# A change to a kernel

A Trainium2 kernel in raw Bass. Each change is traced through the code before it is run; then its result is given, and at the end why.

## The inputs

From the reference program:

~~~python
D_MODEL = 1024
BATCH = 1
SEQ = 256
DEPTH = 2
CHUNK = 64
Q_BLOCK = 128
HEAD_DIM = 64
EPS = 1e-6
ROPE_THETA = 500000.0
ROPE_DIMS = HEAD_DIM // 4
A_HEADS = 4
A_VDIM = 2 * HEAD_DIM
B_HEADS = 8
B_LEFT_CHUNKS = 8
B_BAND = (B_LEFT_CHUNKS + 1) * CHUNK
REL_CLIP = 128
C_HEADS = 8
BRANCH_WIDTH = 512
N_BRANCH = 3
PEER_HEADS = 8
N_KEYS = 128
N_EXPERTS = N_KEYS * N_KEYS
PEER_QDIM = 256
PEER_HALF = PEER_QDIM // 2
PEER_TOPK = 16
PEER_TOKEN_BLOCK = 128
A_QK_W = A_HEADS * 2 * HEAD_DIM
A_V_W = A_HEADS * A_VDIM
B_W = B_HEADS * HEAD_DIM
C_W = C_HEADS * HEAD_DIM
GATE_W = N_BRANCH * D_MODEL
SPLIT_SIZES = (A_QK_W, A_QK_W, A_V_W, B_W, B_W, B_W, C_W, C_W, C_W, GATE_W)
SPLIT_POINTS = tuple(int(v) for v in np.cumsum(SPLIT_SIZES)[:-1])
IN_COLS = sum(SPLIT_SIZES)
kernel_name = 'hybrid_diff_band_stickbreak_peer'
_drawn_inputs = setup_inputs
def setup_inputs(seed: int = 0) -> dict:
    key = jax.random.key(seed)
    ks = jax.random.split(key, 20)
    nrm = lambda k, shape, sc: jax.random.normal(k, shape, jnp.float32) * sc
    gain = lambda k, shape: 1.0 + 0.02 * jax.random.normal(k, shape, jnp.float32)
    return {
        'x': nrm(ks[0], (BATCH, SEQ, D_MODEL), 1.0),
        'norm1_g': gain(ks[1], (DEPTH, D_MODEL)),
        'w_in': nrm(ks[2], (DEPTH, D_MODEL, IN_COLS), D_MODEL ** -0.5),
        'a_qnorm_g': gain(ks[3], (DEPTH, HEAD_DIM)),
        'a_knorm_g': gain(ks[4], (DEPTH, HEAD_DIM)),
        'lam_q1': nrm(ks[5], (DEPTH, HEAD_DIM), 0.1),
        'lam_k1': nrm(ks[6], (DEPTH, HEAD_DIM), 0.1),
        'lam_q2': nrm(ks[7], (DEPTH, HEAD_DIM), 0.1),
        'lam_k2': nrm(ks[8], (DEPTH, HEAD_DIM), 0.1),
        'a_subln_g': gain(ks[9], (DEPTH, A_VDIM)),
        'b_qnorm_g': gain(ks[10], (DEPTH, HEAD_DIM)),
        'b_knorm_g': gain(ks[11], (DEPTH, HEAD_DIM)),
        'b_rel_bias': nrm(ks[12], (DEPTH, B_HEADS, 2 * REL_CLIP + 1), 0.1),
        'w_branch': nrm(ks[13], (DEPTH, N_BRANCH, BRANCH_WIDTH, D_MODEL), BRANCH_WIDTH ** -0.5),
        'w_out': nrm(ks[14], (DEPTH, D_MODEL, D_MODEL), D_MODEL ** -0.5),
        'norm2_g': gain(ks[15], (DEPTH, D_MODEL)),
        'peer_wq': nrm(ks[16], (DEPTH, D_MODEL, PEER_HEADS * PEER_QDIM), D_MODEL ** -0.5),
        'peer_subkeys': nrm(ks[17], (DEPTH, 2, PEER_HEADS, N_KEYS, PEER_HALF), PEER_HALF ** -0.5),
        'peer_u': nrm(ks[18], (DEPTH, N_EXPERTS, D_MODEL), D_MODEL ** -0.5),
        'peer_v': nrm(ks[19], (DEPTH, N_EXPERTS, D_MODEL), PEER_HEADS ** -0.5),
    }
def setup_inputs(seed=0):
    import zlib
    import numpy as np
    out = dict(_drawn_inputs(seed))
    spreads = {}
    factors = {'b_qnorm_g': 4.161, 'b_knorm_g': 4.197}
    for name, (base, spread) in spreads.items():
        noise = np.random.default_rng([zlib.crc32(name.encode()), seed]).standard_normal(out[name].shape)
        drawn = base * np.exp(spread * noise) if base else spread * noise
        out[name] = __import__('jax').numpy.asarray(drawn.astype(out[name].dtype))
    for name, factor in factors.items():
        out[name] = (out[name] * factor).astype(out[name].dtype)
    return out
~~~

## The kernel

This version passes the check below. Parts that the changes do not touch are left out, as marked.

~~~python
import math
from contextlib import ExitStack
import numpy as np
import concourse.bass as bass
from concourse import mybir
D, T, LAYERS = 1024, 256, 2
P = 128
TT = T // P
KC = D // P
HD = 64
A_HEADS, B_HEADS, C_HEADS = 4, 8, 8
PEER_HEADS, KEYS, TOPK = 8, 128, 16
REL = 128
SLOTS, SLOT = 4, 1024
N_QKV, N_GATE, N_BR, N_OUT, N_WQ = 36, 24, 12, 8, 16
N_STREAM = N_QKV + N_GATE + N_BR + N_OUT + N_WQ
PAIRS = KEYS // 2
EARLY = 18
FILL = 32
KEPT = FILL + EARLY
LATE = PAIRS - KEPT
N_EARLY = 2 * EARLY
N_LAYER = N_STREAM + 4 * PAIRS
N_POOL = N_EARLY + 2
N_DVE = N_LAYER - N_POOL
N_FILL = N_STREAM - 2
N_LATE = N_FILL + 2 * FILL
N_V = N_LATE + 4 * LATE
GROUPS = T // 4
ROUNDS = N_LAYER // SLOTS
N_USED = 27 + 12 + 6 + 8
UP_ORDER = (2, 1, 0)
EPS = 1e-6
SCALE = HD ** -0.5
NEG = -1e30
C_N1, C_N2, C_SUB, C_LAMI, C_OML, C_COS, C_SIN = 0, 8, 16, 17, 18, 19, 35
C_GAIN, C_LAM = 51, 307
N_PAR = 563
TOK, VV, QKT, GATE, YT, MRG, BIAS, SCR = 0, 6144, 9216, 15360, 21504, 24576, 26624, 28672
ROPE, LAMW, PAR, MASKS = MRG, MRG + 256, SCR + 3072, SCR + 3072 + 608
SRING, PTR, YSQ, YAN, UPT = 0, 1536, 2560, 3584, 4608
PQT, SSB, CAND, EQ, TOPV, TOPI, TOPF, BV, BEST_D = (
    0, 4096, 9216, 11264, 13312, 13824, 14336, 14848, 16384)
class Signal:
    def __init__(self, sem, per_layer, start=0):
        self.sem, self.per_layer, self.start = sem, per_layer, start
    def at(self, layer, n):
        return layer * self.per_layer + (self.start + n)
class Count:
    def __init__(self):
        self.n = 0
    def one(self, ins):
        self.n += 1
def build(nc, x_in, stream, w_u, w_v, subk, params, bias_in, out):
    F = mybir.dt.float32
    FR = mybir.dt.float32r
    U32 = mybir.dt.uint32
    BF = mybir.dt.bfloat16
    ALU = mybir.AluOpType
    ACT = mybir.ActivationFunctionType
    AX = mybir.AxisListType
    ctx = ExitStack()
    with ctx:
        def sb(name, shape, dt=F):
            return ctx.enter_context(nc.sbuf_tensor(name, shape, dt))
        def sem(name):
            return ctx.enter_context(nc.semaphore(name))
        def overlay(*tensors):
            with ExitStack() as region:
                return [region.enter_context(nc.sbuf_tensor(n, shape, dt)) for n, shape, dt in tensors]
# ... lines 71 to 79 left out
        ya_rs = sb("ya_rs", [P, 2, 4])
        lam = sb("lam", [P, 8])
        gsum = sb("gsum", [P, 8])
        ginv = sb("ginv", [P, 8])
        raw = sb("raw", [P, SLOTS, SLOT])
        w_hi = sb("w_hi", [P, SLOTS, SLOT], FR)
        w_lo = sb("w_lo", [P, SLOTS, SLOT], FR)
        hT_hi = sb("hT_hi", [P, KC, T], FR)
        hT_lo = sb("hT_lo", [P, KC, T], FR)
        hot = overlay(("hot_0", [P, 2, 4, KEYS], F), ("hot_1", [P, 2, 4, KEYS], F))
        wgt_hi, wgt_lo = overlay(("wgt_hi", [P, 2, 512], FR), ("wgt_lo", [P, 2, 512], FR))
        sb("hot_or_wgt", [P, 2 * 2 * 4 * KEYS])
        x = sb("x", [P, TT, D])
        route, = overlay(("route", [P, 3, T], F))
        act_h = sb("act_h", [P, 2, 512])
        _, m_hi, m_lo = overlay(("at_tok", [P, TOK + 8], F), ("m_hi", [P, KC, T], FR), ("m_lo", [P, KC, T], FR))
        _, y_hi, y_lo = overlay(("at_qkt", [P, QKT], F), ("y_hi", [P, 3, 4, T], FR), ("y_lo", [P, 3, 4, T], FR))
        arena = sb("arena", [P, KEYS * T])
        ps = ctx.enter_context(nc.psum_tensor("ps", [P, 8, 512], F))
        def view(off, *shape):
            n = int(np.prod(shape))
            v = arena[:, off:off + n]
            names = "abcd"[:len(shape)]
            if len(shape) == 1:
                return v
            spec = f"p ({' '.join(names)}) -> p {' '.join(names)}"
            return v.rearrange(spec, **dict(zip(names, shape)))
# ... lines 107 to 140 left out
        G = view(0, KEYS, T)
# ... lines 142 to 149 left out
        hi_ready = Signal(sem("hi_ready"), N_LAYER, SLOTS)
        w_ready = Signal(sem("w_ready"), N_DVE, SLOTS)
        early_ready = Signal(sem("early_ready"), N_POOL)
# ... lines 153 to 219 left out
        route_ready = Signal(sem("route_ready"), 2)
        hot_ready = Signal(sem("hot_ready"), GROUPS)
# ... lines 222 to 228 left out
        dve_chain, act_chain, pool_chain = sem("dve_chain"), sem("act_chain"), sem("pool_chain")
        dve_loop = sem("dve_loop")
        seen_sp, seen_dve, seen_pool, seen_pe = sem("seen_sp"), sem("seen_dve"), sem("seen_pool"), sem("seen_pe")
        stored = sem("stored")
        M_CT, M_G0, M_CZ, M_G4, M_ABT, M_G8 = 18, 22, 26, 32, 36, 44
        def proj_bank(m):
            if m >= M_G8:
                return (1, 1, 0, 1)[m - M_G8]
            return m % 8 if m < 18 else (m - 18) % 4
        def gate_m(g):
            return (M_G0, M_G4, M_G8)[g // 4] + g % 4
# ... lines 240 to 254 left out
        SCORE_BANK = (2, 6)
        GATE_STEPS = (0, 1, 2, 3, 7, 8, 11, 12)
        def by_head(i):
            return (i % 8) // 4, i % 4
        def fill_key(pair):
            return KEYS - N_EARLY - 2 * (pair + 1)
        def c_heads(c):
            if c < 2:
                return 1, c, [c + 2 * j for j in range(4)]
            par_, g = (c - 2) % 2, (c - 2) // 2
            return 0, par_, [par_ + 4 * g, par_ + 4 * g + 2]
        block = ctx.enter_context(nc.Block())
        @block.sync
        def _(sp):
            sp.dma_start(x[:], x_in).then_inc(x_loaded, 16)
            def load(layer, n, slot, source, signal=w_ready):
                sp.wait_ge(signal.sem, signal.at(layer, n))
                sp.sem_inc(seen_sp, 1)
                sp.dma_start(raw[:, slot, :], source).then_inc(w_loaded[slot].sem, 16)
            with sp.Fori(0, LAYERS) as layer:
                with sp.Fori(0, N_STREAM // SLOTS) as r:
                    for k in range(SLOTS):
                        load(layer, r * SLOTS + (k + 1 - SLOTS), k,
                             stream[bass.ds(layer * N_STREAM + (r * SLOTS + k), 1), :, :].rearrange(
                                 "a p n -> p (a n)"))
                def load_u(j, n, slot, signal=w_ready):
                    load(layer, n, slot, w_u[bass.ds(layer * KEYS + j, 1), :, :].rearrange("a p n -> p (a n)"), signal)
                def load_v(j, n, slot):
                    load(layer, n, slot, w_v[bass.ds(layer, 1), :, bass.ds(j, 1), :].rearrange(
                        "a p b n -> p (a b n)"))
                for i in range(SLOTS):
                    load_u(KEYS - N_EARLY + i, N_STREAM + i + 1 - SLOTS, i)
                with sp.Fori(1, N_EARLY // SLOTS) as r:
                    for i in range(SLOTS):
                        load_u(r * SLOTS + (KEYS - N_EARLY + i), r * SLOTS + (i + 1 - SLOTS), i, early_ready)
                for n in range(2 * FILL):
                    if n < SLOTS + 2:
                        load_u(fill_key(n // 2) + n % 2, N_EARLY + n + 1 - SLOTS, n % SLOTS, early_ready)
                    else:
                        load_u(fill_key(n // 2) + n % 2, N_FILL + n + 1 - SLOTS, n % SLOTS)
                for i in range(SLOTS):
                    load_u(i, N_LATE + i + 1 - SLOTS, i)
                for e in range(2):
                    load_v(e, N_LATE + 1 + e, e)
                with sp.Fori(1, LATE - 1) as p:
                    for e in range(2):
                        load_u(p * 2 + (2 + e), p * 4 + (N_LATE - 1 + e), 2 + e)
                    for e in range(2):
                        load_v(p * 2 + e, p * 4 + (N_LATE + 1 + e), e)
                for e in range(2):
                    load_v(2 * LATE - 2 + e, N_V - 5 + e, 2 + e)
# ... lines 306 to 312 left out
        def _(pool):
            own = Count()
            def fill(t, value):
                own.one(nc.gpsimd.memset(t, value).then_inc(pool_chain, 1))
            fill(ident[:], 0.0)
            fill(blockmask[:], 0.0)
            fill(half_neg[:], -0.5)
            pool.wait_ge(pool_chain, own.n)
            own.one(nc.gpsimd.affine_select(out=ident[:], in_=ident[:], compare_op=ALU.not_equal, fill=1.0,
                                              base=0, pattern=[[-1, P]], channel_multiplier=1).then_inc(pool_chain, 1))
            own.one(nc.gpsimd.memset(blockmask[0:64, P + 64:2 * P], NEG).then_inc(pool_chain, 1))
            own.one(nc.gpsimd.iota(iota[:], pattern=[[1, P]], base=0, channel_multiplier=0,
                                     allow_small_or_imprecise_dtypes=True).then_inc(pool_chain, 1))
            pool.wait_ge(pool_chain, own.n)
            pool.sem_inc(constants, 1)
            pool.wait_ge(pool_chain, own.n)
            pool.sem_clear(pool_chain)
            own.n = 0
            with pool.Fori(0, LAYERS) as layer:
                pool.wait_ge(layer_done.sem, layer_done.at(layer, 0))
                pool.sem_inc(seen_pool, 1)
                def inverse_root(dst, src, count, wait_for, n, ready):
                    pool.wait_ge(wait_for.sem, wait_for.at(layer, n))
                    pool.sem_inc(seen_pool, 1)
                    own.one(nc.gpsimd.tensor_scalar(dst, src, 1.0 / count, EPS, ALU.mult, ALU.add).then_inc(pool_chain, 1))
                    pool.wait_ge(pool_chain, own.n)
                    nc.gpsimd.tensor_tensor(dst, dst, half_neg[:, 0:dst.shape[-1]], ALU.pow
                                            ).then_inc(ready.sem, 1)
                for t in range(TT):
                    inverse_root(rstd[:, t:t + 1], ssq[:, t:t + 1], D, squared, t + 1, rstd_ready)
                for mask in (ones, strict, below):
                    own.one(nc.gpsimd.memset(mask, 1.0).then_inc(pool_chain, 1))
                pool.wait_ge(pool_chain, own.n)
                own.one(nc.gpsimd.affine_select(out=strict, in_=strict, compare_op=ALU.is_gt, fill=0.0, base=0,
                                                pattern=[[1, P]], channel_multiplier=-1).then_inc(pool_chain, 1))
                nc.gpsimd.affine_select(out=below, in_=below, compare_op=ALU.is_gt, fill=0.0, base=0,
                                        pattern=[[-1, P]], channel_multiplier=1).then_inc(masks_ready.sem, 1)
                pool.wait_ge(bias_loaded.sem, bias_loaded.at(layer, 16))
                pool.sem_inc(seen_pool, 1)
                nc.gpsimd.tensor_tensor(bias[:], bias[:],
                                        blockmask[:].unsqueeze(1).broadcast_to([P, B_HEADS, 2 * P]),
                                        ALU.add).then_inc(bias_ready.sem, 1)
                def mask_keeps():
                    for i in range(2):
                        pool.wait_ge(logs_summed.sem, logs_summed.at(layer, i + 1))
                        pool.sem_inc(seen_pool, 1)
                        if i == 0:
                            pool.wait_ge(masks_ready.sem, masks_ready.at(layer, 1))
                            pool.sem_inc(seen_pool, 1)
                            blocks = ce[:, 0:2, :].rearrange("p a (h q) -> p (a h) q", q=P)
# ... lines 363 to 368 left out
                                                strict.unsqueeze(1).broadcast_to([P, blocks.shape[1], P]), ALU.mult
                                                ).then_inc(keep_ready.sem, 1)
                for i in range(8):
                    inverse_root(qk_rs[:, i, :], qk_ss[:, i, :], HD, ss_ready, i + 1, qkrs_ready)
                mask_keeps()
                for t in range(TT):
                    inverse_root(ya_rs[:, t, :], ya_ss[:, t, :], P, ya_ssr, t + 1, ya_rsr)
                for t in range(TT):
                    inverse_root(rstd[:, t:t + 1], ssq[:, t:t + 1], D, squared, TT + t + 1, rstd_ready)
                with pool.Fori(0, N_EARLY // SLOTS) as r:
                    for i in range(SLOTS):
                        pool.wait_ge(hi_ready.sem, hi_ready.at(layer, r * SLOTS + (N_STREAM + i + 1)))
                        pool.sem_inc(seen_pool, 1)
                        nc.gpsimd.tensor_tensor(w_lo[:, i, :], raw[:, i, :], w_hi[:, i, :].bitcast(F), ALU.subtract
                                                ).then_inc(early_ready.sem, 1)
                for e in range(2):
                    pool.wait_ge(hi_ready.sem, hi_ready.at(layer, N_STREAM + N_EARLY + e + 1))
                    pool.sem_inc(seen_pool, 1)
                    nc.gpsimd.tensor_tensor(w_lo[:, e, :], raw[:, e, :], w_hi[:, e, :].bitcast(F), ALU.subtract
                                            ).then_inc(early_ready.sem, 1)
                pool.wait_ge(pool_chain, own.n)
                pool.sem_clear(pool_chain)
                own.n = 0
        @block.tensor
        def _(pe):
            mm = nc.tensor.matmul
            for s in (h_mm, v_mm, g_mm):
                pe.sem_inc(s.sem, s.start)
            def product(out_, left, right, start, stop, group=False):
                mm(out_, left[0], right[0], start=start, stop=False, skip_group_check=group)
                mm(out_, left[0], right[1], start=False, stop=False, skip_group_check=group)
                return mm(out_, left[1], right[0], start=False, stop=stop, skip_group_check=group)
            pe.wait_ge(constants, 1)
            def transposes(dst, src, count):
                for q in range(count):
                    last = nc.tensor.transpose(dst[:, q * P:(q + 1) * P], src[:, q * P:(q + 1) * P], ident[:])
                return last
            with pe.Fori(0, LAYERS) as layer:
                def norm_transposes(which):
                    for n in range(4):
                        t, half = n // 2, n % 2
                        if half == 0:
                            pe.wait_ge(xs_ready.sem, xs_ready.at(layer, 2 * which + t + 1))
                        transposes(ps[:, n, :], xs[:, t, half * 512:(half + 1) * 512], 4
                                   ).then_inc(normT_mm.sem, 1)
                def by_token(lhs, bank, n0, signal, first_wait, lhs_wait=lambda k: None):
                    for k in range(4):
                        pe.wait_ge(w_ready.sem, w_ready.at(layer, n0 + k + 1))
                        lhs_wait(k)
                        for t in range(TT):
# ... lines 419 to 429 left out
                def by_feature(bank, n0, signal, parts=(0, 1)):
                    for c2 in parts:
                        pe.wait_ge(w_ready.sem, w_ready.at(layer, n0 + c2 + 1))
                        for kc in range(KC):
                            last = product(ps[:, bank, c2 * T:(c2 + 1) * T],
                                           [w[:, (n0 + c2) % SLOTS, kc * P:(kc + 1) * P] for w in (w_hi, w_lo)],
                                           [h[:, kc, :] for h in (hT_hi, hT_lo)], start=(kc == 0), stop=(kc == KC - 1))
                        last.then_inc((w_used if c2 == 0 else signal).sem, 1)
# ... lines 438 to 440 left out
                    def bank_free(t):
                        if 2 * cb + t >= 8:
                            pe.wait_ge(proj_ev.sem, proj_ev.at(layer, 2 * cb + t - 7))
                    by_token((hT_hi, hT_lo), lambda t: proj_bank(2 * cb + t), 4 * cb, proj_mm, bank_free)
                def feature_tile(m, ten, t):
                    transposes(ps[:, proj_bank(m), :], tok[:, ten, t, :], 4).then_inc(proj_mm.sem, 1)
# ... lines 447 to 449 left out
                def gate_tiles(g0):
                    for g in range(g0, g0 + 4):
                        pe.wait_ge(proj_ev.sem, proj_ev.at(layer, gate_m(g) - 3))
                        by_feature(proj_bank(gate_m(g)), N_QKV + 2 * g, proj_mm)
# ... lines 454 to 493 left out
                def score(i):
                    t, ch = by_head(i)
                    q_, k_ = (0, 1) if i < 8 else (2, 3)
                    for c in range(2):
                        rows = slice(64 * c, 64 * c + 64)
                        last = mm(ps[:, SCORE_BANK[i % 2] + c, 0:(t + 1) * P],
                                  qkT[rows, q_, ch, t * P:(t + 1) * P], qkT[rows, k_, ch, 0:(t + 1) * P],
                                  start=True, stop=True)
                    last.then_inc(score_mm.sem, 1)
                def prob_transposes(i):
                    t, _ = by_head(i)
                    pe.wait_ge(prob_ready.sem, prob_ready.at(layer, i + 1))
                    if i >= 2:
                        pe.wait_ge(probT_ready.sem, probT_ready.at(layer, i - 1))
                    elif i == 0:
                        pe.wait_ge(yc_ready.sem, yc_ready.at(layer, 2))
                    for c in range(1 if i < 8 else 2):
                        last = transposes(ps[:, 4 + i % 2, c * (t + 1) * P:(c + 1) * (t + 1) * P],
                                          sring[:, i % 3, c, :], t + 1)
                    last.then_inc(probT_mm.sem, 1)
# ... lines 514 to 569 left out
                for c in range(2):
                    by_token((m_hi, m_lo), lambda t: 4 + 2 * c + t, N_STREAM - N_WQ - N_OUT + 4 * c, wout_mm,
                             lambda t: None,
                             lambda k: pe.wait_ge(merged_ready.sem, merged_ready.at(layer, k + 1)) if c == 0 else None)
                norm_transposes(1)
                pe.wait_ge(hT_ready.sem, hT_ready.at(layer, 8))
# ... lines 576 to 589 left out
                with pe.Fori(0, EARLY // 2) as r:
                    for k in range(2):
                        pe.wait_ge(early_gelu.sem, early_gelu.at(layer, r * 2 + (k - 1)))
                        for e in range(2):
                            pe.wait_ge(early_ready.sem, early_ready.at(layer, r * SLOTS + (2 * k + e + 1)))
                            for kc in range(KC):
                                last = product(ps[:, 2 + k, e * T:(e + 1) * T],
# ... lines 597 to 599 left out
                        last.then_inc(early_mm.sem, 1)
                def route_transposes(t):
                    pe.wait_ge(rt_ready.sem, rt_ready.at(layer, t + 1))
                    transposes(ps[:, t, :], rt_tok[:, t, :, :].rearrange("p a b -> p (a b)"), 3
                               ).then_inc(rtT_mm.sem, 1)
                def gate_group(n, k):
                    pe.wait_ge(hot_weighted.sem, hot_weighted.at(layer, n + 1))
                    pe.wait_ge(g_ready.sem, g_ready.at(layer, n - 1))
                    for q in range(4):
                        last = mm(ps[:, k, q * P:(q + 1) * P], hot[k][:, 0, q, :], hot[k][:, 1, q, :],
                                  start=True, stop=True)
                    last.then_inc(g_mm.sem, 1)
                def fill_slot(u, k, e, first=False):
                    if first:
                        pe.wait_ge(early_ready.sem, early_ready.at(layer, N_EARLY + e + 1))
                    else:
                        pe.wait_ge(w_ready.sem, w_ready.at(layer, u * 2 + (N_FILL + e + 1)))
                    for kc in range(KC):
                        last = product(ps[:, 2 + k, e * T:(e + 1) * T],
                                       [w[:, 2 * k + e, kc * P:(kc + 1) * P] for w in (w_hi, w_lo)],
                                       [h[:, kc, :] for h in (hT_hi, hT_lo)], start=(kc == 0), stop=(kc == KC - 1))
                    last.then_inc(fill_mm.sem, 1)
                def fill_pair(u, k):
                    pe.wait_ge(fill_used.sem, fill_used.at(layer, u - 1))
                    for e in range(2):
                        fill_slot(u, k, e)
                        gate_group(u * 2 + e, e)
                route_transposes(0)
                pe.wait_ge(early_gelu.sem, early_gelu.at(layer, EARLY - 1))
                fill_slot(0, 0, 0, first=True)
                route_transposes(1)
                gate_group(0, 0)
                fill_slot(0, 0, 1, first=True)
                gate_group(1, 1)
                pe.wait_ge(early_gelu.sem, early_gelu.at(layer, EARLY))
                pe.sem_inc(seen_pe, 1)
                with pe.Fori(0, FILL // 2 - 1) as it:
                    fill_pair(it * 2 + 1, 1)
                    fill_pair(it * 2 + 2, 0)
                fill_pair(FILL - 1, 1)
                def hidden(p, k, slot, n):
                    pe.wait_ge(gelu_ready.sem, gelu_ready.at(layer, p - 1))
                    for e in range(2):
                        pe.wait_ge(w_ready.sem, w_ready.at(layer, n + (e + 1)))
                        for kc in range(KC):
                            last = product(ps[:, k, e * T:(e + 1) * T],
                                           [w[:, slot + e, kc * P:(kc + 1) * P] for w in (w_hi, w_lo)],
                                           [h[:, kc, :] for h in (hT_hi, hT_lo)], start=(kc == 0), stop=(kc == KC - 1))
                    last.then_inc(h_mm.sem, 1)
                def expert_out(p, k, slot, n, first=False, final=False):
                    pe.wait_ge(wgt_ready.sem, wgt_ready.at(layer, p + 1))
                    for e in range(2):
                        pe.wait_ge(w_ready.sem, w_ready.at(layer, n + (e + 1)))
                        for t in range(TT):
                            for half in range(2):
                                last = product(ps[:, 4 + 2 * t + half, :],
                                               [w[:, k, e * T + t * P:e * T + (t + 1) * P] for w in (wgt_hi, wgt_lo)],
                                               [w[:, slot + e, half * 512:(half + 1) * 512] for w in (w_hi, w_lo)],
                                               start=(first and e == 0), stop=(final and e == 1),
                                               group=True)
                    last.then_inc(v_mm.sem, 1)
                def u_and_v(p, k, first=False):
                    hidden(p + 1, 1 - k, 2, p * 4 + (N_LATE + 2))
                    expert_out(p, k, 0, p * 4 + (N_LATE + 4), first)
# ... lines 664 to 676 left out
        def _(act):
# ... lines 678 to 683 left out
            with act.Fori(0, LAYERS) as layer:
                def load_small():
                    act.wait_ge(wgt_ready.sem, wgt_ready.at(layer, 0))
                    act.dma_start(par[:], params[bass.ds(layer, 1), :, :].rearrange("a p n -> p (a n)")
                                  ).then_inc(par_loaded.sem, 16)
                    act.dma_start(bias[:].rearrange("p a b -> p (a b)"),
                                  bias_in[bass.ds(layer, 1), :, :].rearrange("a p n -> p (a n)")
                                  ).then_inc(bias_loaded.sem, 16)
                def split(n):
                    if n < SLOTS:
                        act.wait_ge(v_mm.sem, v_mm.at(layer, n // 2 - 1))
                    else:
                        sig, count = used(n - SLOTS)
                        act.wait_ge(sig.sem, sig.at(layer, count))
                    w = w_loaded[n % SLOTS]
                    act.wait_ge(w.sem, w.at(layer, 16 * (n // SLOTS + 1)))
                    f(w_hi[:, n % SLOTS, :], raw[:, n % SLOTS, :], ACT.Copy).then_inc(hi_ready.sem, 1)
                def square_sums(done, n):
                    for t in range(TT):
                        act.wait_ge(done.sem, done.at(layer, n + t))
                        f(nsq[:, t, :], x[:, t, :], ACT.Square, accum_out=ssq[:, t:t + 1]
                          ).then_inc(squared.sem, 1)
                def norm_rows(which):
                    for t in range(TT):
                        act.wait_ge(rstd_ready.sem, rstd_ready.at(layer, 2 * which + t + 1))
                        f(xs[:, t, :], x[:, t, :], ACT.Copy, scale=rstd[:, t:t + 1]).then_inc(xs_ready.sem, 1)
                    for n in range(4):
                        t, half = n // 2, n % 2
                        act.wait_ge(gained.sem, gained.at(layer, 4 * which + n + 1))
                        f(hT_hi[:, 4 * half:4 * half + 4, t * P:(t + 1) * P],
                          htmp[:, n, :].rearrange("p (a b) -> p a b", a=4), ACT.Copy).then_inc(hT_hi_ready.sem, 1)
# ... lines 715 to 734 left out
                def take_feature_tile(m, ten, t):
                    act.wait_ge(proj_mm.sem, proj_mm.at(layer, m + 1))
                    f(qkT[:, ten, :, t * P:(t + 1) * P], ps[:, proj_bank(m), :].rearrange("p (a b) -> p a b", a=4),
                      ACT.Copy).then_inc(proj_ev.sem, 1)
                def take_gate(g):
                    act.wait_ge(proj_mm.sem, proj_mm.at(layer, gate_m(g) + 1))
                    f(gates[:, 2 * g:2 * g + 2, :], ps[:, proj_bank(gate_m(g)), :].rearrange(
                        "p (a b) -> p a b", a=2), ACT.Copy).then_inc(proj_ev.sem, 1)
                def take_gates(g0):
                    for g in range(g0, g0 + 4):
                        for k in range(2):
                            split(N_QKV + 2 * g + k + SLOTS)
                        take_gate(g)
# ... lines 748 to 780 left out
                def take_probT(i):
                    t, _ = by_head(i)
                    n = (1 if i < 8 else 2) * (t + 1) * P
                    act.wait_ge(probT_mm.sem, probT_mm.at(layer, i + 1))
                    if i >= 2:
                        act.wait_ge(mix_mm.sem, mix_mm.at(layer, i - 1))
                    f(ptr[:, i % 2, 0:n], ps[:, 4 + i % 2, 0:n], ACT.Copy).then_inc(probT_ready.sem, 1)
                def take_yb(t):
                    act.wait_ge(mix_mm.sem, mix_mm.at(layer, 12 + 4 * t))
                    f(yT[:, 1, :, t * P:(t + 1) * P], ps[:, t, :].rearrange("p (a b) -> p a b", a=4), ACT.Copy
                      ).then_inc(yb_ready.sem, 1)
# ... lines 792 to 823 left out
                def split_e(slot, rnd, sig, count):
                    act.wait_ge(sig.sem, sig.at(layer, count))
                    act.wait_ge(w_loaded[slot].sem, w_loaded[slot].at(layer, rnd * 16 + 16))
                    f(w_hi[:, slot, :], raw[:, slot, :], ACT.Copy).then_inc(hi_ready.sem, 1)
                for n in range(N_WQ // 2):
# ... lines 829 to 835 left out
                    f(pqT[:, 2 * n:2 * n + 2, :], ps[:, 4 + n % 4, :].rearrange("p (a b) -> p a b", a=2),
                      ACT.Copy).then_inc(pq_ready.sem, 1)
                for n in range(8):
                    act.wait_ge(s_mm.sem, s_mm.at(layer, n + 1))
                    f(scores[:, n // 4, (n % 4) * 4:(n % 4) * 4 + 4, :],
                      ps[:, n, :].rearrange("p (a b) -> p a b", a=4), ACT.Copy).then_inc(s_ready.sem, 1)
                def early_pair(q, k, rnd, first=False, between=()):
                    for e in range(2):
                        sig, count = used(N_STREAM - 2 + e) if first else (early_mm, q)
                        split_e(2 * (1 - k) + e, rnd, sig, count)
                    for t in between:
                        exponents(t)
                    act.wait_ge(early_mm.sem, early_mm.at(layer, q + 1))
                    at = KEYS - N_EARLY
                    f(G[:, at:at + 2, :] if first else G[:, bass.ds(q * 2 + at, 2), :],
                      ps[:, 2 + k, :].rearrange("p (a b) -> p a b", a=2), ACT.Gelu).then_inc(early_gelu.sem, 1)
                def early_pairs(q0, count):
                    with act.Fori(0, count // 2) as r:
                        for k in range(2):
                            early_pair(r * 2 + (q0 + k), 1 - k, r + (N_STREAM // SLOTS + (q0 + k + 1) // 2))
                def exponents(t):
                    act.wait_ge(best_ready.sem, best_ready.at(layer, t + 1))
                    f(bd[:, t, :], bd[:, t, :], ACT.Exp).then_inc(best_exp.sem, 1)
# ... lines 859 to 862 left out
                def fill_split(n, sig, count):
                    split_e(n % SLOTS, (N_STREAM + N_EARLY + n) // SLOTS, sig, count)
                for e in range(2):
                    fill_split(e, early_mm, EARLY - 1)
                act.wait_ge(early_mm.sem, early_mm.at(layer, EARLY))
                f(G[:, KEYS - 2:KEYS, :], ps[:, 3, :].rearrange("p (a b) -> p a b", a=2), ACT.Gelu
                  ).then_inc(early_gelu.sem, 1)
                for e in range(2):
                    fill_split(2 + e, early_mm, EARLY)
                for t in range(TT):
                    act.wait_ge(rtT_mm.sem, rtT_mm.at(layer, t + 1))
                    f(route[:, :, t * P:(t + 1) * P], ps[:, t, 0:3 * P].rearrange("p (a b) -> p a b", a=3),
                      ACT.Copy).then_inc(route_ready.sem, 1)
                act.wait_ge(route_ready.sem, route_ready.at(layer, 2))
                def weigh_hot(n):
                    act.wait_ge(hot_ready.sem, hot_ready.at(layer, n + 1))
                    for q in range(4):
                        row = hot[n % 2][:, 0, q, :]
                        last = f(row, row, ACT.Copy, scale=route[:, 2, 4 * n + q:4 * n + q + 1])
                    last.then_inc(hot_weighted.sem, 1)
                def take_group(n):
                    act.wait_ge(kept_done.sem, kept_done.at(layer, n + 1))
                    top = fill_key(n // 2 - 1)
                    f(G[:, 0:top, 4 * n:4 * n + 4],
                      ps[:, n % 2, :].rearrange("p (t j) -> p j t", t=4)[:, 0:top, :], ACT.Copy
                      ).then_inc(g_ready.sem, 1)
                for n in range(2):
                    weigh_hot(n)
# ... lines 891 to 906 left out
                FIRST = (N_STREAM + N_EARLY + 2 * FILL) // SLOTS
                def experts(p, k, first=False):
                    rnd = p + FIRST
                    if not first:
                        for e in range(2):
                            split_e(2 + e, rnd, h_mm, p + 1)
                    act.wait_ge(h_mm.sem, h_mm.at(layer, p + 1))
                    act.wait_ge(wgt_ready.sem, wgt_ready.at(layer, p - 1))
                    f(act_h[:, k, :], ps[:, k, :], ACT.Gelu).then_inc(gelu_ready.sem, 1)
                    for e in range(2):
                        sig, count = (h_mm, 1) if first else (v_mm, p)
                        split_e(e, rnd + 1, sig, count)
# ... lines 919 to 934 left out
        def _(dve):
# ... lines 936 to 941 left out
            with dve.Fori(0, LAYERS) as layer:
                def split(n):
                    for i in n:
                        dve.wait_ge(hi_ready.sem, hi_ready.at(layer, i + 1))
                        v.tensor_tensor(w_lo[:, i % SLOTS, :], raw[:, i % SLOTS, :],
                                        w_hi[:, i % SLOTS, :].bitcast(F), ALU.subtract).then_inc(w_ready.sem, 1)
# ... lines 948 to 979 left out
                def head_sums(i):
                    dve.wait_ge(sq_ready.sem, sq_ready.at(layer, i + 1))
                    v.tensor_reduce(qk_ss[:, i, :], sq[:, i, :].rearrange("p (h d) -> p h d", h=8), AX.X, ALU.add
                                    ).then_inc(ss_ready.sem, 1)
# ... lines 984 to 1080 left out
                def ya_sums(t):
                    dve.wait_ge(ya_sq.sem, ya_sq.at(layer, t + 1))
                    v.tensor_reduce(ya_ss[:, t, :], ysq[:, t, :].rearrange("p (h d) -> p h d", h=4), AX.X, ALU.add
                                    ).then_inc(ya_ssr.sem, 1)
                def ya_norm(t):
                    dve.wait_ge(ya_rsr.sem, ya_rsr.at(layer, t + 1))
                    v.tensor_tensor(yan[:, t, :].rearrange("p (h d) -> p h d", h=4),
                                    ps[:, t, :].rearrange("p (h d) -> p h d", h=4),
                                    ya_rs[:, t, :].unsqueeze(2).broadcast_to([P, 4, P]), ALU.mult
                                    ).then_inc(ya_normed.sem, 1)
# ... lines 1091 to 1102 left out
                def split_outputs(b, done):
                    dve.wait_ge(done.sem, done.at(layer, 2))
                    own.one(v.tensor_copy(y_hi[:, b, :, :], yT[:, b, :, :]).then_inc(dve_chain, 1))
                    dve.wait_ge(dve_chain, own.n)
                    v.tensor_tensor(y_lo[:, b, :, :], yT[:, b, :, :], y_hi[:, b, :, :].bitcast(F), ALU.subtract
                                    ).then_inc(y_split.sem, 1)
# ... lines 1109 to 1137 left out
                def add_out(n):
                    c, t = n // 2, n % 2
                    dve.wait_ge(wout_mm.sem, wout_mm.at(layer, n + 1))
                    v.tensor_tensor(x[:, t, c * 512:(c + 1) * 512], x[:, t, c * 512:(c + 1) * 512],
                                    ps[:, 4 + n, :], ALU.add).then_inc(x_mid.sem, 1)
# ... lines 1143 to 1184 left out
                def places(t):
# ... lines 1186 to 1194 left out
                    for s in range(2):
                        own.one(v.tensor_tensor(chosen, pabf[:, s].unsqueeze(3).broadcast_to([P, 8, 16, 16]),
                                                iota[:, 0:16].unsqueeze(1).unsqueeze(1).broadcast_to([P, 8, 16, 16]),
                                                ALU.is_equal).then_inc(dve_chain, 1))
                        dve.wait_ge(dve_chain, own.n)
                        own.one(v.tensor_tensor(eq[:], chosen,
                                                keys[:, :, s, :].unsqueeze(2).broadcast_to([P, 8, 16, 16]),
                                                ALU.mult).then_inc(dve_chain, 1))
                        dve.wait_ge(dve_chain, own.n)
                        own.one(v.tensor_reduce(rt_tok[:, t, s, :].rearrange("p (h k) -> p h k", h=8), eq[:], AX.X,
                                                ALU.add).then_inc(dve_chain, 1))
                def weights(t):
                    dve.wait_ge(best_exp.sem, best_exp.at(layer, t + 1))
                    if t:
                        dve.wait_ge(rt_ready.sem, rt_ready.at(layer, t))
                    own.one(v.tensor_reduce(gsum[:], bd[:, t, :].rearrange("p (h k) -> p h k", h=8), AX.X, ALU.add).then_inc(dve_chain, 1))
                    dve.wait_ge(dve_chain, own.n)
                    own.one(v.reciprocal(ginv[:], gsum[:]).then_inc(dve_chain, 1))
                    dve.wait_ge(dve_chain, own.n)
                    v.tensor_tensor(rt_tok[:, t, 2, :].rearrange("p (h k) -> p h k", h=8),
                                    bd[:, t, :].rearrange("p (h k) -> p h k", h=8),
                                    ginv[:].unsqueeze(2).broadcast_to([P, 8, 16]), ALU.mult
                                    ).then_inc(rt_ready.sem, 1)
# ... lines 1218 to 1222 left out
                weights(1)
                def split_e(n, slot):
                    dve.wait_ge(hi_ready.sem, hi_ready.at(layer, n + (N_POOL + 1)))
                    v.tensor_tensor(w_lo[:, slot, :], raw[:, slot, :], w_hi[:, slot, :].bitcast(F), ALU.subtract
                                    ).then_inc(w_ready.sem, 1)
                def make_hot(n):
                    tokens = slice(4 * n, 4 * n + 4)
                    v.tensor_tensor(hot[n % 2][:], iota[:].unsqueeze(1).unsqueeze(1).broadcast_to([P, 2, 4, KEYS]),
                                    route[:, 0:2, tokens].unsqueeze(3).broadcast_to([P, 2, 4, KEYS]),
                                    ALU.is_equal).then_inc(hot_ready.sem, 1)
                def keep(n):
                    dve.wait_ge(g_mm.sem, g_mm.at(layer, n + 1))
                    top = fill_key(n // 2 - 1)
                    kept = G[:, top:KEYS, 4 * n:4 * n + 4]
                    v.tensor_tensor(kept, kept, ps[:, n % 2, :].rearrange("p (t j) -> p j t", t=4)[:, top:KEYS, :],
                                    ALU.mult).then_inc(kept_done.sem, 1)
                def weigh_fill(u):
                    built = 8 * (u + 1)
                    dve.wait_ge(g_ready.sem, g_ready.at(layer, 2 * u + 2))
                    dve.wait_ge(fill_gelu.sem, fill_gelu.at(layer, u + 1))
                    pair = G[:, fill_key(u):fill_key(u) + 2, 0:built]
                    v.tensor_tensor(pair, pair, ps[:, 2 + u % 2, :].rearrange("p (a b) -> p a b", a=2)[:, :, 0:built],
                                    ALU.mult).then_inc(fill_used.sem, 1)
                split_e(N_FILL + 2, 2)
                dve.wait_ge(route_ready.sem, route_ready.at(layer, 2))
                dve.sem_inc(seen_dve, 1)
                for n in range(2):
                    make_hot(n)
                dve.wait_ge(early_gelu.sem, early_gelu.at(layer, EARLY))
                for u in range(FILL):
                    last_pair = u == FILL - 1
                    keep(2 * u)
                    if not last_pair:
                        make_hot(2 * u + 2)
                    split_e(N_FILL + 2 * u + 3, (2 * u + 3) % SLOTS)
                    keep(2 * u + 1)
                    if not last_pair:
                        make_hot(2 * u + 3)
                    weigh_fill(u)
                    if not last_pair:
                        split_e(N_FILL + 2 * u + 4, (2 * u + 4) % SLOTS)
                def weigh(p, k, at):
                    dve.wait_ge(gelu_ready.sem, gelu_ready.at(layer, p + 1))
                    a = act_h[:, k, :].rearrange("p (a b) -> p a b", a=2)
                    v.tensor_tensor(a, a, G[:, at, :], ALU.mult).then_inc(dve_loop, 1)
                    dve.wait_ge(dve_loop, 1)
                    dve.sem_inc(seen_dve, 1)
                    dve.wait_ge(v_mm.sem, v_mm.at(layer, p - 1))
                    v.tensor_copy(wgt_hi[:, k, :], act_h[:, k, :]).then_inc(dve_loop, 1)
                    dve.wait_ge(dve_loop, 2)
                    dve.sem_clear(dve_loop)
                    v.tensor_tensor(wgt_lo[:, k, :], act_h[:, k, :], wgt_hi[:, k, :].bitcast(F), ALU.subtract
                                    ).then_inc(wgt_ready.sem, 1)
                def experts(p, k, at):
                    for e in range(2):
                        split_e(p * 4 + (N_LATE + 2 + e), 2 + e)
                    weigh(p, k, at)
                    for e in range(2):
                        split_e(p * 4 + (N_LATE + 4 + e), e)
# ... lines 1282 to 1288 left out
                dve.wait_ge(kept_done.sem, kept_done.at(layer, GROUPS))
                dve.wait_ge(fill_used.sem, fill_used.at(layer, FILL))
                dve.sem_inc(seen_dve, 1)
                with dve.Fori(0, KEPT // 2) as it:
# ... lines 1293 to 1311 left out
def kernel(x, norm1_g, w_in, a_qnorm_g, a_knorm_g, lam_q1, lam_k1, lam_q2, lam_k2, a_subln_g, b_qnorm_g,
# ... lines 1313 to 1315 left out
    L = LAYERS
    f32 = np.float32
    def arr(a):
        return np.asarray(a)
    def chunk_pairs(w, blocks):
        return w.reshape(L, 4, 2, P, blocks, 512).transpose(0, 4, 1, 3, 2, 5).reshape(L, 4 * blocks, P, SLOT)
    def columns(w):
        n = w.shape[-1] // P
        return w.reshape(L, KC, P, n, P).transpose(0, 3, 2, 1, 4).reshape(L, n, P, SLOT)
# ... lines 1325 to 1335 left out
    def everywhere(a):
        return np.broadcast_to(a[:, None, :], (L, P, a.shape[-1]))
# ... lines 1338 to 1341 left out
    def table(a):
        return np.broadcast_to(a.astype(f32).reshape(TT, P, 8).transpose(1, 0, 2).reshape(1, P, 16), (L, P, 16))
# ... lines 1344 to 1359 left out
    args = [nc.dram_tensor(k, a.shape, mybir.dt.from_np(a.dtype), kind="ExternalInput").ap()
            for k, a in arrays.items()]
    out = nc.dram_tensor("out_0", (P, TT, D), mybir.dt.float32, kind="ExternalOutput").ap()
# ... lines 1363 to 1366 left out
~~~

## The check

Each version is built for the chip and then run in the instruction-level simulator with its race detector on. The run must end, and the outputs must be finite and agree with the reference within bounds. A version can fail by a data race, a semaphore race, a deadlock, NaN or inf, wrong values, a read of memory that it has not written, or a refusal by the build. The simulator fills memory that was never written with NaN and refuses most reads of bytes that still belong to an earlier tile. The race detector takes semaphore waits and drains, with what follows from them, as order. Queue order serves between TensorE's matmuls and transposes, except in the row-tile case below; on another engine it does not order a compute instruction's write after an earlier compute instruction's read, whatever the distance. It also counts as data races, when nothing orders them, two engines on one PSUM bank and 32-partition quadrant, reads included; two matmuls from different row tiles of one tiling mode into one bank and quadrant; and two Pool instructions in which different Q7 cores both read or both write the same 16 partitions, the cores being counted from each operand's start partition. A wait on an engine's compute instruction covers its earlier compute instructions. Most reads of SBUF or PSUM bytes last written under another tensor's name are refused, padding included.

## Change 1, to the kernel above

~~~diff
--- before.py
+++ after.py
@@ -21,10 +21,9 @@
 LATE = PAIRS - KEPT
 N_EARLY = 2 * EARLY
 N_LAYER = N_STREAM + 4 * PAIRS
-N_POOL = N_EARLY + 2
+N_POOL = N_EARLY + 2 * FILL
 N_DVE = N_LAYER - N_POOL
-N_FILL = N_STREAM - 2
-N_LATE = N_FILL + 2 * FILL
+N_LATE = N_STREAM
 N_V = N_LATE + 4 * LATE
 GROUPS = T // 4
 ROUNDS = N_LAYER // SLOTS
@@ -86,11 +85,12 @@
         w_lo = sb("w_lo", [P, SLOTS, SLOT], FR)
         hT_hi = sb("hT_hi", [P, KC, T], FR)
         hT_lo = sb("hT_lo", [P, KC, T], FR)
-        hot = overlay(("hot_0", [P, 2, 4, KEYS], F), ("hot_1", [P, 2, 4, KEYS], F))
+        hot = overlay(("hot_0", [P, 2, 4, KEYS], FR), ("hot_1", [P, 2, 4, KEYS], FR))
         wgt_hi, wgt_lo = overlay(("wgt_hi", [P, 2, 512], FR), ("wgt_lo", [P, 2, 512], FR))
         sb("hot_or_wgt", [P, 2 * 2 * 4 * KEYS])
+        hot_lo = sb("hot_lo", [P, 2, 4, KEYS], FR)
         x = sb("x", [P, TT, D])
-        route, = overlay(("route", [P, 3, T], F))
+        route, route_w = overlay(("route", [P, 2, T], F), ("route_w", [P, 2, T], FR))
         act_h = sb("act_h", [P, 2, 512])
         _, m_hi, m_lo = overlay(("at_tok", [P, TOK + 8], F), ("m_hi", [P, KC, T], FR), ("m_lo", [P, KC, T], FR))
         _, y_hi, y_lo = overlay(("at_qkt", [P, QKT], F), ("y_hi", [P, 3, 4, T], FR), ("y_lo", [P, 3, 4, T], FR))
@@ -288,12 +288,9 @@
                     for i in range(SLOTS):
                         load_u(r * SLOTS + (KEYS - N_EARLY + i), r * SLOTS + (i + 1 - SLOTS), i, early_ready)
                 for n in range(2 * FILL):
-                    if n < SLOTS + 2:
-                        load_u(fill_key(n // 2) + n % 2, N_EARLY + n + 1 - SLOTS, n % SLOTS, early_ready)
-                    else:
-                        load_u(fill_key(n // 2) + n % 2, N_FILL + n + 1 - SLOTS, n % SLOTS)
+                    load_u(fill_key(n // 2) + n % 2, N_EARLY + n + 1 - SLOTS, n % SLOTS, early_ready)
                 for i in range(SLOTS):
-                    load_u(i, N_LATE + i + 1 - SLOTS, i)
+                    load_u(i, N_POOL + i + 1 - SLOTS, i, early_ready)
                 for e in range(2):
                     load_v(e, N_LATE + 1 + e, e)
                 with sp.Fori(1, LATE - 1) as p:
@@ -375,17 +372,12 @@
                     inverse_root(ya_rs[:, t, :], ya_ss[:, t, :], P, ya_ssr, t + 1, ya_rsr)
                 for t in range(TT):
                     inverse_root(rstd[:, t:t + 1], ssq[:, t:t + 1], D, squared, TT + t + 1, rstd_ready)
-                with pool.Fori(0, N_EARLY // SLOTS) as r:
+                with pool.Fori(0, N_POOL // SLOTS) as r:
                     for i in range(SLOTS):
                         pool.wait_ge(hi_ready.sem, hi_ready.at(layer, r * SLOTS + (N_STREAM + i + 1)))
                         pool.sem_inc(seen_pool, 1)
                         nc.gpsimd.tensor_tensor(w_lo[:, i, :], raw[:, i, :], w_hi[:, i, :].bitcast(F), ALU.subtract
                                                 ).then_inc(early_ready.sem, 1)
-                for e in range(2):
-                    pool.wait_ge(hi_ready.sem, hi_ready.at(layer, N_STREAM + N_EARLY + e + 1))
-                    pool.sem_inc(seen_pool, 1)
-                    nc.gpsimd.tensor_tensor(w_lo[:, e, :], raw[:, e, :], w_hi[:, e, :].bitcast(F), ALU.subtract
-                                            ).then_inc(early_ready.sem, 1)
                 pool.wait_ge(pool_chain, own.n)
                 pool.sem_clear(pool_chain)
                 own.n = 0
@@ -606,14 +598,13 @@
                     pe.wait_ge(hot_weighted.sem, hot_weighted.at(layer, n + 1))
                     pe.wait_ge(g_ready.sem, g_ready.at(layer, n - 1))
                     for q in range(4):
-                        last = mm(ps[:, k, q * P:(q + 1) * P], hot[k][:, 0, q, :], hot[k][:, 1, q, :],
-                                  start=True, stop=True)
+                        mm(ps[:, k, q * P:(q + 1) * P], hot[k][:, 0, q, :], hot[k][:, 1, q, :],
+                           start=True, stop=False)
+                        last = mm(ps[:, k, q * P:(q + 1) * P], hot_lo[:, k, q, :], hot[k][:, 1, q, :],
+                                  start=False, stop=True)
                     last.then_inc(g_mm.sem, 1)
-                def fill_slot(u, k, e, first=False):
-                    if first:
-                        pe.wait_ge(early_ready.sem, early_ready.at(layer, N_EARLY + e + 1))
-                    else:
-                        pe.wait_ge(w_ready.sem, w_ready.at(layer, u * 2 + (N_FILL + e + 1)))
+                def fill_slot(u, k, e):
+                    pe.wait_ge(early_ready.sem, early_ready.at(layer, u * 2 + (N_EARLY + e + 1)))
                     for kc in range(KC):
                         last = product(ps[:, 2 + k, e * T:(e + 1) * T],
                                        [w[:, 2 * k + e, kc * P:(kc + 1) * P] for w in (w_hi, w_lo)],
@@ -626,10 +617,10 @@
                         gate_group(u * 2 + e, e)
                 route_transposes(0)
                 pe.wait_ge(early_gelu.sem, early_gelu.at(layer, EARLY - 1))
-                fill_slot(0, 0, 0, first=True)
+                fill_slot(0, 0, 0)
                 route_transposes(1)
                 gate_group(0, 0)
-                fill_slot(0, 0, 1, first=True)
+                fill_slot(0, 0, 1)
                 gate_group(1, 1)
                 pe.wait_ge(early_gelu.sem, early_gelu.at(layer, EARLY))
                 pe.sem_inc(seen_pe, 1)
@@ -871,14 +862,14 @@
                     fill_split(2 + e, early_mm, EARLY)
                 for t in range(TT):
                     act.wait_ge(rtT_mm.sem, rtT_mm.at(layer, t + 1))
-                    f(route[:, :, t * P:(t + 1) * P], ps[:, t, 0:3 * P].rearrange("p (a b) -> p a b", a=3),
-                      ACT.Copy).then_inc(route_ready.sem, 1)
+                    f(route[:, :, t * P:(t + 1) * P], ps[:, t, 0:2 * P].rearrange("p (a b) -> p a b", a=2), ACT.Copy)
+                    f(route_w[:, 0, t * P:(t + 1) * P], ps[:, t, 2 * P:3 * P], ACT.Copy).then_inc(route_ready.sem, 1)
                 act.wait_ge(route_ready.sem, route_ready.at(layer, 2))
                 def weigh_hot(n):
                     act.wait_ge(hot_ready.sem, hot_ready.at(layer, n + 1))
                     for q in range(4):
                         row = hot[n % 2][:, 0, q, :]
-                        last = f(row, row, ACT.Copy, scale=route[:, 2, 4 * n + q:4 * n + q + 1])
+                        last = f(row, row.bitcast(F), ACT.Copy, scale=route_w[:, 0, 4 * n + q:4 * n + q + 1].bitcast(F))
                     last.then_inc(hot_weighted.sem, 1)
                 def take_group(n):
                     act.wait_ge(kept_done.sem, kept_done.at(layer, n + 1))
@@ -1229,7 +1220,12 @@
                     tokens = slice(4 * n, 4 * n + 4)
                     v.tensor_tensor(hot[n % 2][:], iota[:].unsqueeze(1).unsqueeze(1).broadcast_to([P, 2, 4, KEYS]),
                                     route[:, 0:2, tokens].unsqueeze(3).broadcast_to([P, 2, 4, KEYS]),
-                                    ALU.is_equal).then_inc(hot_ready.sem, 1)
+                                    ALU.is_equal).then_inc(dve_chain, 1)
+                    own.n += 1
+                    dve.wait_ge(dve_chain, own.n)
+                    v.tensor_tensor(hot_lo[:, n % 2], hot[n % 2][:, 0].bitcast(F),
+                                    route_w[:, 1, tokens].bitcast(F).unsqueeze(2).broadcast_to([P, 4, KEYS]),
+                                    ALU.mult).then_inc(hot_ready.sem, 1)
                 def keep(n):
                     dve.wait_ge(g_mm.sem, g_mm.at(layer, n + 1))
                     top = fill_key(n // 2 - 1)
@@ -1243,9 +1239,11 @@
                     pair = G[:, fill_key(u):fill_key(u) + 2, 0:built]
                     v.tensor_tensor(pair, pair, ps[:, 2 + u % 2, :].rearrange("p (a b) -> p a b", a=2)[:, :, 0:built],
                                     ALU.mult).then_inc(fill_used.sem, 1)
-                split_e(N_FILL + 2, 2)
-                dve.wait_ge(route_ready.sem, route_ready.at(layer, 2))
-                dve.sem_inc(seen_dve, 1)
+                for t in range(TT):
+                    dve.wait_ge(route_ready.sem, route_ready.at(layer, t + 1))
+                    own.one(v.tensor_tensor(route_w[:, 1, t * P:(t + 1) * P], ps[:, t, 2 * P:3 * P],
+                                            route_w[:, 0, t * P:(t + 1) * P].bitcast(F), ALU.subtract).then_inc(dve_chain, 1))
+                dve.wait_ge(dve_chain, own.n)
                 for n in range(2):
                     make_hot(n)
                 dve.wait_ge(early_gelu.sem, early_gelu.at(layer, EARLY))
@@ -1254,13 +1252,14 @@
                     keep(2 * u)
                     if not last_pair:
                         make_hot(2 * u + 2)
-                    split_e(N_FILL + 2 * u + 3, (2 * u + 3) % SLOTS)
+                    if last_pair:
+                        split_e(N_LATE + 1, 1)
                     keep(2 * u + 1)
                     if not last_pair:
                         make_hot(2 * u + 3)
                     weigh_fill(u)
-                    if not last_pair:
-                        split_e(N_FILL + 2 * u + 4, (2 * u + 4) % SLOTS)
+                    if u == FILL - 2:
+                        split_e(N_LATE, 0)
                 def weigh(p, k, at):
                     dve.wait_ge(gelu_ready.sem, gelu_ready.at(layer, p + 1))
                     a = act_h[:, k, :].rearrange("p (a b) -> p a b", a=2)
~~~

### Trace

1. Hunks in order.
   - Constants: `N_POOL` becomes 36+64=100. `N_DVE` becomes 352-100=252. `N_LATE` becomes 96. `N_FILL` is removed.
   - Buffers: `hot_0/1` become FR, `hot_lo` [P,2,4,128] is new, and `route`/`route_w` replace the three-row `route`.
   - SP: all fill loads, and the first four late loads, wait on `early_ready`.
   - Pool: one loop of 25 trips makes `w_lo` for every early and fill slot.
   - PE: `gate_group` issues two FR matmuls per q, and `fill_slot` waits on `early_ready`.
   - ACT: the route copy is split in two, and `weigh_hot` scales by `route_w[:,0]`.
   - DVE: `make_hot` writes `hot` and then `hot_lo`, a residual `route_w[:,1]` is computed from PSUM banks 0 and 1, and the fill splits disappear except the two late ones.

2. Do the counts close? A layer has 96 stream slots, 100 early and fill slots, 4*14=56 late slots and 100 kept V slots, 352 in all. Pool makes 100. DVE makes 96+56+100=252, which is `N_DVE`. `N_V`=96+56=152, and 152+100=252. The counts agree.

3. Pool loop. At r=0, i=0 it waits `hi_ready` 97. At r=9 (first fill slot, index 132) it waits 133. At r=24, i=3 it waits 196. Each trip adds 4 to `early_ready`, ending at 100, which equals `per_layer`. No increment is left over for layer 1.

4. SP refills. Fill n=0 waits `early_ready` 33, which is the Pool read of slot 0 at index 32. n=5 waits 38 for slot 1, index 37. n=63 waits 97+(63-60)-1+1=100, which needs correcting: 36+63+1-4=96, the Pool read of index 95, slot 3. The four late loads wait 97 to 100, the reads of indices 96 to 99 in slots 0 to 3. ACT's read of `raw` comes before each of these, since Pool waits `hi_ready`. `load_v(0)` waits `w_ready` 97, which DVE's `split_e(N_LATE, 0)` supplies.

5. Can `w_lo` be overwritten while PE reads it? Pool writes it after `hi_ready`, and `split_e` on ACT raises that after waiting for the PE use of the slot; the printed first cases are `early_mm` at EARLY-1 and EARLY. The later fill waits on ACT are in left-out lines and do not change. PE reads pair u at `u * 2 + (N_EARLY + e + 1)`: u=0 gives 37 and 38, u=31 gives 99 and 100. These match Pool's order.

6. The handover of `w_lo` from Pool to DVE: `split_e(N_LATE, 0)` waits `hi_ready` 96+101=197, the 197th split (index 196, slot 0). It follows u=30, and slot 1 follows `keep(62)` of u=31. The old code put `N_FILL + 64` and `N_FILL + 65` at those same points, so DVE meets ACT's late splits where it did. The Pool write of slot 0 precedes through `early_ready`, the PE use and ACT. Could the removed DVE splits leave a cycle? Pool has nothing else to wait for at this stage, and its chain is ACT, Pool, PE, ACT with an earlier slot each time. No cycle forms.

7. Space. `hot_lo` adds 4096 bytes. In bytes the printed tensors are: arena 131072, raw and both w 49152, hT 16384, `hot_or_wgt` 8192, x 8192, `act_h` 4096, `hot_lo` 4096, small ones 128. That is 221312 of 229376. The left-out allocations cannot be totalled exactly; ident, iota and blockmask need at least about 2 KiB. The Trainium skill's SBUF page gives 208 KiB after the software DMA scratch, but the passing version already holds 217216 in printed tensors, so that reserve does not bind this kernel. About 5 KiB plausibly remains, less whatever software DMA scratch is still reserved.

8. Overlay sizes. `route` is 512 floats and `route_w` 512, together 1024, exactly `act_h`. Nothing spills into `m_hi` or the arena. `hot_0/1` keep 8192 bytes under `hot_or_wgt`.

9. Who writes `route_w` before it is read? Row 0: ACT, then `route_ready`. Row 1: DVE, then `dve.wait_ge(dve_chain, own.n)`. All bytes read were last written under those names. Is the late `act_h` Gelu ordered after the last read of `route_w[:,1]`? ACT's `weigh_hot(63)` waits `hot_ready` 64, raised by the very multiply that reads it. In layer 1, DVE's write there follows `route_ready`, whose chain passes through PE and ACT, which waited on the earlier `wgt_ready`.

10. PSUM banks 0 and 1. DVE reads bank t after `route_ready` t+1, raised by the second ACT copy of that bank, so ACT is finished there. While DVE reads bank 0, PE may transpose into bank 1 or fill bank 2. PE's next write of bank 0 is `gate_group(0, 0)`, waiting `hot_weighted` 1, then `hot_ready` 1, then both residual operations. The first ACT copy has no increment, but the second one's wait covers it. The banks never meet.

11. `make_hot(n)`: the first write of `hot` is waited through `dve_chain` before `hot_lo` reads it. ACT rescales row 0 in place only after `hot_ready`, which comes after that read. Reuse: `make_hot(2)` comes after `keep(0)` waited `g_mm` 1, and `make_hot(63)` after `keep(61)` waited `g_mm` 62. The group's increment is on its last matmul, so both `hot` and `hot_lo` reads are covered.

12. Does `dve_chain` survive the extra counts? There are 2+64=66 more per layer, in Python loops, each counted in `own.n`. The clear is in left-out lines. Since `weights(1)` counts into it too and no clear is printed between, the clear must come after the fill code or at the end, where the same counter would include the new increments.

13. Operands and values. `hot_lo[:, n % 2]`, `hot[...][:, 0]` and the broadcast are all [P,4,128]. DVE reads one PSUM input. Both matmul operands are FR, written as FR. The second matmul of q has `start=False` right after its own `start=True`, so the bits are set. The next q's clear touches bits only, and q's group is closed by then, as the Trainium skill's PSUM page describes. Hot rows are 0 or 1, so 1*hi and 1*lo are exact, and hi+lo recovers the weight to roughly fp32.

14. The removed `dve.wait_ge(route_ready.sem, ...2)` is replaced by the waits for t=0 and t=1. The removed `seen_dve` increment gates nothing printed.

15. Forecast: no fault follows from the printed lines. The riskiest new access is the DVE read of `ps[:, t, 2P:3P]` beside ACT and PE, closed by `route_ready.at(layer, t + 1)` on one side and `hot_weighted` on the other. Remaining doubt lies in the space total and in left-out lines.

Verdict before the run: it passes the check (chance of passing: 87 in 100).

### Result

The version passed the check. It also gave the right result on a Trainium2 chip.

## Why change 1 passed

A near version read memory that it had not written, or went out of bounds:

~~~text
RuntimeError: Attempt to read data for sbuf tensor hot_0 (id: 24) accessed memory that's potentially conflicting with
  - hot_lo (line 64, 
~~~

From that version to this one:

~~~diff
--- before.py
+++ after.py
@@ -87,7 +87,7 @@
         hT_lo = sb("hT_lo", [P, KC, T], FR)
         hot = overlay(("hot_0", [P, 2, 4, KEYS], FR), ("hot_1", [P, 2, 4, KEYS], FR))
-        hot_lo = sb("hot_lo", [P, 2, 4, KEYS], FR)
         wgt_hi, wgt_lo = overlay(("wgt_hi", [P, 2, 512], FR), ("wgt_lo", [P, 2, 512], FR))
         sb("hot_or_wgt", [P, 2 * 2 * 4 * KEYS])
+        hot_lo = sb("hot_lo", [P, 2, 4, KEYS], FR)
         x = sb("x", [P, TT, D])
         route, route_w = overlay(("route", [P, 2, T], F), ("route_w", [P, 2, T], FR))
@@ -1253,8 +1253,12 @@
                     if not last_pair:
                         make_hot(2 * u + 2)
+                    if last_pair:
+                        split_e(N_LATE + 1, 1)
                     keep(2 * u + 1)
                     if not last_pair:
                         make_hot(2 * u + 3)
                     weigh_fill(u)
+                    if u == FILL - 2:
+                        split_e(N_LATE, 0)
                 def weigh(p, k, at):
                     dve.wait_ge(gelu_ready.sem, gelu_ready.at(layer, p + 1))
~~~

The place most easily broken is the address of `hot_lo`. `overlay` closes its own `ExitStack`, so the bytes of `hot_0` and `hot_1` are free again until `sb("hot_or_wgt", [P, 2 * 2 * 4 * KEYS])` claims them: 8192 bytes a partition, 4096 for each. Here `hot_lo` is allocated after that line, so it lies beyond both hot buffers and beyond `wgt_hi`/`wgt_lo`.

In the near version `hot_lo` stood between the `hot` overlay and the claim. There it was allocated from the freed bytes, 4096 against the 4096 of `hot_0`, and the message reports that the two share memory. `make_hot` writes `hot_lo[:, n % 2]`, and a later read of `hot_0` is refused. The message names `hot_0` and `hot_lo` but not the instruction; ACT's in-place read in `weigh_hot` is the likely one, since the multiply in `make_hot` reads `hot` just after `hot` was written. The deciding rule is the check's: most reads of bytes last written under another tensor's name are refused. The reuse of freed bytes comes from the code.

The near version also lacked `split_e(N_LATE, 0)` and `split_e(N_LATE + 1, 1)`. `w_ready` would then be two short; what that alone would do is not run. With them, DVE makes 96+56+100=252, equal to `N_DVE`.

The values hold because the residual row and `hot_lo` are ordered by `dve_chain`, `route_ready` and `hot_ready`.

The trace in hindsight. The forecast was right. Step 8 came nearest the real risk with "`hot_0/1` keep 8192 bytes under `hot_or_wgt`", but no step asked where `hot_lo` is allocated relative to that claim; the near version's run shows this decides. Steps 2 and 6 closed the split counts properly, and steps 10 and 11 the new accesses.

Step 4 first gave "=100" for the last fill load; the value is 36+63+1-4=96, which the same step then states.

Step 7's "About 5 KiB plausibly remains" and step 12's place for the `dve_chain` clear rested on left-out lines; the pass settles that the space fits and the counting works in this check.

To carry over. When a buffer that needs bytes of its own is added beside tensors whose allocation scope closes before a later tensor reserves their bytes, check that the new allocation does not come between the two.
